# A change to a kernel

A Trainium2 kernel in raw Bass. Each change is traced through the code before it is run; then its result is given, and at the end why.

## The inputs

From the reference program:

~~~python
D_MODEL = 1024
BATCH = 1
SEQ = 1024
DEPTH = 2
GRID_W = 64
CTX_LEN = 256
MLA_HEADS = 8
MLA_NOPE = 64
MLA_ROPE = 32
MLA_V = 64
MLA_QK = MLA_NOPE + MLA_ROPE
MLA_WIDTH = MLA_HEADS * MLA_V
Q_RANK = 256
KV_RANK = 128
SC_WIDTH = 256
SC_K = 3
CF_WIDTH = 256
CF_K = 31
D_MIX = MLA_WIDTH + SC_WIDTH + CF_WIDTH
IN_SPLITS = (Q_RANK, KV_RANK, MLA_ROPE, MLA_WIDTH, SC_WIDTH, SC_WIDTH, SC_WIDTH, SC_WIDTH, 2 * CF_WIDTH, CF_WIDTH)
D_IN = Q_RANK + KV_RANK + MLA_ROPE + MLA_WIDTH + 4 * SC_WIDTH + 3 * CF_WIDTH
ROPE_THETA = 10000.0
Q_BLOCK = 128
EPS = 1e-6
LN_EPS = 1e-5
DEPTH_2 = 1
N_BRANCH = 3
BRANCH_WIDTH = 512
SSM_HEADS = 8
SSM_HEAD_DIM = 64
SSM_INNER = 512
SSM_GROUPS = 2
SSM_STATE = 128
SSM_CONV = 4
SSD_CHUNK = 128
SSM_XBC = SSM_INNER + 2 * SSM_GROUPS * SSM_STATE
SB_HEADS = 4
SB_HEAD_DIM = 128
SB_INNER = 512
SB_BLOCK = 128
GDN_HEADS = 4
GDN_HEAD_DIM = 128
GDN_INNER = 512
GDN_CONV = 4
GDN_CHUNK = 64
MOE_GROUPS = 4
EXPERTS_PER_GROUP = 8
N_EXPERTS = 32
def setup_inputs(seed=0):
    out = dict(first_inputs(seed))
    for name, value in second_inputs(seed + 1).items():
        if name != "x":
            out[name + "_2"] = value
    return out
def setup_inputs(seed=0):
    import zlib
    import numpy as np
    out = dict(_drawn_inputs(seed))
    spreads = {}
    factors = {'ctx': 4.997,
     'q_norm_w': 8.0,
     'kv_norm_w': 8.0,
     'q_head_norm_w': 8.0,
     'k_head_norm_w': 8.0,
     'cf_conv_b': 7.451,
     'cf_ln_w': 8.0,
     'cf_ln_b': 8.0,
     'cf_pw_b': 7.261,
     'b_ada_2': 3.131,
     'norm_mix_2': 8.0,
     'norm_ffn_2': 6.846,
     'ssm_conv_b_2': 33.77,
     'ssm_d_2': 64.0,
     'ssm_norm_2': 8.0,
     'sb_q_norm_2': 8.0,
     'sb_k_norm_2': 8.0,
     'gdn_a_log_2': 2.676,
     'gdn_norm_2': 8.0,
     'b_group_2': 25.211,
     'b_router_2': 8.0}
    for name, (base, spread) in spreads.items():
        noise = np.random.default_rng([zlib.crc32(name.encode()), seed]).standard_normal(out[name].shape)
        drawn = base * np.exp(spread * noise) if base else spread * noise
        out[name] = jnp.asarray(drawn.astype(out[name].dtype))
    for name, factor in factors.items():
        out[name] = (out[name] * factor).astype(out[name].dtype)
    return out
~~~

## The kernel

This version passes the check below. Parts that the changes do not touch are left out, as marked.

~~~python
import collections
from contextlib import ExitStack, contextmanager
import numpy as np
import concourse.bass as bass
from concourse import mybir
ALU = mybir.AluOpType
ACT = mybir.ActivationFunctionType
AX = mybir.AxisListType
F32 = mybir.dt.float32
F32R = mybir.dt.float32r
P = 128
D = 1024
# ... lines 13 to 40 left out
def sbuf(nc, name, shape, dtype):
    return nc.sbuf_tensor(f"{name}_{nc.next_id()}", shape, dtype)
# ... lines 43 to 110 left out
def load_vectors(nc, k, a, o):
    rows, tiles = vector_rows(a)
    k.at = {name: (tile, row) for name, tile, row, _, _, _, _ in rows}
    with ExitStack() as es, stage(nc, "cleared mats_in sel_in rows_in turned copied") as s, nc.Block() as block:
# ... lines 115 to 121 left out
        def _(sp):
            sp.dma_start(k.mats[:, :, :], a.mats).then_inc(s.mats_in, 16)
# ... lines 124 to 168 left out
def weight_ring(nc, name):
    with ExitStack() as es:
        s = es.enter_context(stage(nc, "ring_in0 ring_in1 ring_rounded ring_rest"))
        w = es.enter_context(nc.sbuf_tensor(f"{name}_w_{nc.next_id()}", [P, 2, DK, P], F32, side="right"))
        rest = nc.alloc_sbuf_tensor_at(f"{name}_r_{nc.next_id()}", [P, 2, DK, P], F32R, offset=nc.sbuf_top)
        hi = es.enter_context(nc.sbuf_tensor(f"{name}_hi_{nc.next_id()}", [P, 2, DK, P], F32R, side="right"))
# ... lines 175 to 179 left out
def round_half(nc, ring, act, n):
    c = n % 2
    act.wait_ge(ring.w_in[c], 16 * (n // 2) + 16)
    nc.scalar.activation(ring.hi[:, c, :, :], ring.w[:, c, :, :], ACT.Copy).then_inc(ring.rounded, 1)
def rest_half(nc, ring, eng, n):
    c = n % 2
    eng.wait_ge(ring.rounded, n + 1)
# ... lines 187 to 190 left out
def norm_steps(nc, k, s, norm, ring, tiles):
# ... lines 192 to 195 left out
    summed, fresh = norm.summed, ring.halves == 0
# ... lines 197 to 200 left out
    def sums(pe, i, j):
        n, (t0, w, _) = i * DK + j, blocks[i]
        if i >= 2 and j == 0:
            pe.wait_ge(s.logged, i - 1)
# ... lines 205 to 212 left out
    def scalar(act):
# ... lines 214 to 220 left out
        def take_root(i):
# ... lines 222 to 225 left out
            nc.scalar.activation(log, ps[i % 2][:, 0:w], ACT.Ln, bias=k.eps, scale=1.0 / D).then_inc(s.logged, 1)
            act.wait_ge(s.logged, i + 1)
            if i >= len(root):
                act.wait_ge(s.scaled, (i - len(root) + 1) * DK)
            nc.scalar.activation(r, log, ACT.Exp, scale=-0.5).then_inc(s.rooted, 1)
        def round_chunk(i, j):
# ... lines 232 to 235 left out
            nc.scalar.activation(k.x_r[:, j, t0:t0 + w], k.h[:, j, t0:t0 + w], ACT.Identity,
                                 bias=mod[:, shift_at + j, which:which + 1]).then_inc(s.rounded, 1)
# ... lines 238 to 256 left out
    def vector(dve):
# ... lines 258 to 270 left out
        def take_rest(i, j):
            t0, w, which = blocks[i]
            dve.wait_ge(s.rounded, i * DK + j + 1)
            nc.vector.scalar_tensor_tensor(k.h_r[:, j, t0:t0 + w], k.h[:, j, t0:t0 + w],
                                           mod[:, shift_at + j, which:which + 1], k.x_r[:, j, t0:t0 + w].bitcast(F32),
                                           ALU.add, ALU.subtract).then_inc(s.rest, 1)
        for i in range(len(blocks)):
            dve.wait_ge(s.rooted, i + 1)
# ... lines 279 to 294 left out
def ring_gemm(nc, k, name, ring, parts, blocks, then=None, extra=None, norm=None):
# ... lines 296 to 301 left out
    with ExitStack() as es, stage(nc, names) as s, nc.Block() as block:
# ... lines 303 to 338 left out
        def _(pe):
# ... lines 340 to 343 left out
            def beside_norm():
# ... lines 345 to 347 left out
                for i, (t0, w, _) in enumerate(norm.blocks):
                    here = [b for b in range(nb) if blocks[b][0] + blocks[b][1] == t0 + w]
                    for j in range(DK):
# ... lines 351 to 353 left out
                        for b in here:
                            pe.wait_ge(s.rest, i * DK + j + 1)
# ... lines 356 to 399 left out
def split_gemm(nc, k, name, parts, blocks, extra=None, after=None):
# ... lines 401 to 404 left out
    with ExitStack() as es, stage(nc, names) as s, nc.Block() as block:
        w, rest = es.enter_context(sbuf_views(nc, f"{name}_w", [P, 2, DK, P]))
        hi = es.enter_context(sbuf(nc, f"{name}_hi", [P, 2, DK, P], F32R))
# ... lines 408 to 422 left out
        def _(pool):
            def split(g, slot, part, p, turn):
                for c in range(2):
                    pool.wait_ge(s.rounded, 2 * g + c + 1)
# ... lines 427 to 444 left out
        def _(act):
            act.sem_inc(s.evacuated, per)
            def round_columns(g, c):
                act.wait_ge(w_in[c], 16 * g + 16)
                nc.scalar.activation(hi[:, c, :, :], w[:, c, :, :], ACT.Copy).then_inc(s.rounded, 1)
# ... lines 450 to 555 left out
def conv_branches(nc, k, l, w_in, cf_pw, blocks, u, sc, ring, norm):
# ... lines 557 to 563 left out
    with ExitStack() as es:
# ... lines 565 to 606 left out
        with ExitStack() as es2, stage(nc, names) as s, nc.Block() as block:
            def sb(n, shape):
                return es2.enter_context(sbuf(nc, n, shape, F32))
# ... lines 610 to 653 left out
            def _(act):
# ... lines 655 to 659 left out
                for b in range(nb):
                    r = rt[:, b, 0:w_ids[b]]
                    act.wait_ge(s.spread, b + 1)
                    nc.scalar.activation(r, var[b][:, 0:w_ids[b]], ACT.Ln, bias=k.ln_eps, scale=1.0 / 256)\
                        .then_inc(s.logged, 1)
                for b in range(nb):
                    r = rt[:, b, 0:w_ids[b]]
                    act.wait_ge(s.logged, b + 1)
                    nc.scalar.activation(r, r, ACT.Exp, scale=-0.5).then_inc(s.root, 1)
                for b in range(nb):
                    act.wait_ge(s.normed, 2 * (b + 1))
# ... lines 671 to 674 left out
            def _(dve):
# ... lines 676 to 680 left out
                for b in range(nb):
                    dve.wait_ge(s.root, b + 1)
                    for c in range(2):
                        nc.vector.scalar_tensor_tensor(zb(c, b), zb(c, b), col(k, f"ln_w{l}", c), rt[:, b, 0:w_ids[b]],
                                                       ALU.mult, ALU.mult).then_inc(s.normed, 1)
# ... lines 686 to 703 left out
def norm_groups(nc, k, items):
# ... lines 705 to 708 left out
    with ExitStack() as es, stage(nc, "squared summed logged rooted normed") as s, nc.Block() as block:
# ... lines 710 to 714 left out
        def _(act):
# ... lines 716 to 722 left out
            for i, (chunks, scale) in enumerate(items):
# ... lines 724 to 727 left out
                if i:
                    act.wait_ge(s.rooted, i)
                nc.scalar.activation(lg[:, 0:w], ps[i % 2][:, 0:w], ACT.Ln, bias=k.eps, scale=scale)\
                    .then_inc(s.logged, 1)
                act.wait_ge(s.logged, i + 1)
                if i >= 2:
                    act.wait_ge(s.normed, done[i - 1])
                nc.scalar.activation(rt[i % 2][:, 0:w], lg[:, 0:w], ACT.Exp, scale=-0.5).then_inc(s.rooted, 1)
        @block.tensor
        def _(pe):
            for i, (chunks, _) in enumerate(items):
                if i >= 2:
                    pe.wait_ge(s.logged, i - 1)
# ... lines 741 to 747 left out
        def _(dve):
            for i, (chunks, _) in enumerate(items):
                dve.wait_ge(s.rooted, i + 1)
                for ap, weight in chunks:
                    nc.vector.scalar_tensor_tensor(ap, ap, weight, rt[i % 2][:, 0:ap.shape[1]], ALU.mult, ALU.mult)\
                        .then_inc(s.normed, 1)
def attention(nc, k, a, l, last, cq, ckv, kr, ahead):
# ... lines 755 to 761 left out
    NI, NQ = len(items), len(q_blocks)
# ... lines 763 to 796 left out
    whole, hi, rest = {"q": qt, "k": kt}, {"q": q_hi, "k": k_hi}, {"q": q_rest, "k": k_rest}
    w_head = {x: k.vec[:, k.at[f"{x}_head{l}"][0], k.at[f"{x}_head{l}"][1]:k.at[f"{x}_head{l}"][1] + 1] for x in "qk"}
    names = ("k_in q_in rope_in turned_q lat_squared lat_summed lat_logged lat_rooted normed set_once ident_made kr_made kr_squared kr_step krope_made "
             "v_made v_kept projected squared summed logged rooted rope_step scaled hi_made rest_made "
             "max_scores maxed combined max_row negated scored exped weighed den_logged inverted divided gated "
             "ahead_in0 ahead_in1 added")
    with ExitStack() as es, stage(nc, names) as s, nc.Block() as block:
        def sb(n, shape, dt=F32):
            return es.enter_context(sbuf(nc, n, shape, dt))
# ... lines 806 to 817 left out
        S = [es.enter_context(psum(nc, f"scores{i}", [P, 512], F32)) for i in range(2)]
# ... lines 819 to 859 left out
        def _(pe):
            def project(g, i):
                kind, t0, w = made[i]
                out = J[:, i % 3, 0:w]
                if g == 0:
                    pe.wait_ge(s.normed, normed_by[i + 1])
# ... lines 866 to 884 left out
            def sum_squares(g, i):
                w = made[i][2]
                pe.wait_ge(s.squared, upto(g, i))
                if i >= 1:
                    pe.wait_ge(s.logged, upto(g, i - 1))
# ... lines 890 to 936 left out
            def score(g, n):
# ... lines 938 to 943 left out
                if m >= 2:
                    pe.wait_ge(s.exped, m - 1)
# ... lines 946 to 949 left out
            def weigh(g, n):
# ... lines 951 to 957 left out
                pe.wait_ge(s.exped, m + 1)
                nc.tensor.matmul(O[b % 2][:, 0:w], vp[g // 2 % 2][:, kb, g % 2 * VD:g % 2 * VD + P], pr[m % 3][:, 0:w],
                                 start=kb == 0, stop=kb == nk - 1).then_inc(s.weighed, 1)
# ... lines 961 to 991 left out
        def _(act):
# ... lines 993 to 1002 left out
            def root(g, i):
# ... lines 1004 to 1009 left out
                nc.scalar.activation(r, J[0:QK, 3, 0:made[i][2]], ACT.Ln, bias=k.eps[0:QK, :], scale=1.0 / QK)\
                    .then_inc(s.logged, 1)
                act.wait_ge(s.logged, upto(g, i))
                nc.scalar.activation(r, r, ACT.Exp, scale=-0.5).then_inc(s.rooted, 1)
            def round_made(g, i):
                kind, t0, w = made[i]
                act.wait_ge(s.scaled, upto(g, i))
                nc.scalar.activation(hi[kind][g % 2][0:QK, t0:t0 + w], whole[kind][g % 2][0:QK, t0:t0 + w], ACT.Copy)\
# ... lines 1018 to 1024 left out
            def keep_values(p, n):
                m = min(4, NT - 4 * n)
                act.wait_ge(s.v_made, 3 * p + n + 1)
                if p >= 2:
                    act.wait_ge(s.weighed, 2 * (p - 1) * NI)
# ... lines 1030 to 1043 left out
            def exponential(g, n):
# ... lines 1045 to 1047 left out
                if m >= 3:
                    act.wait_ge(s.weighed, m - 2)
                nc.scalar.activation(pr[m % 3][:, 0:w], S[m % 2][:, 0:w], ACT.Exp, scale=scale).then_inc(s.exped, 1)
            def invert(g, qb):
# ... lines 1052 to 1054 left out
                act.wait_ge(s.weighed, NI * g + done[qb])
# ... lines 1056 to 1069 left out
            def root_latent(i):
# ... lines 1071 to 1077 left out
                if i >= 2:
                    act.wait_ge(s.normed, normed_by[i - 1])
# ... lines 1080 to 1111 left out
        def _(dve):
            step = Chain(dve, s.rope_step)
            def scale_made(g, i):
# ... lines 1115 to 1117 left out
                dve.wait_ge(s.rooted, upto(g, i))
# ... lines 1119 to 1139 left out
            def take_rest(g, i):
# ... lines 1141 to 1143 left out
                nc.vector.tensor_tensor(rest[kind][g % 2][0:QK, t], whole[kind][g % 2][0:QK, t],
                                        hi[kind][g % 2][0:QK, t].bitcast(F32), ALU.subtract).then_inc(s.rest_made, 1)
# ... lines 1146 to 1192 left out
            def scale_latent(i):
                dve.wait_ge(s.lat_rooted, i + 1)
                for ap, weight in latent(i)[0]:
                    nc.vector.scalar_tensor_tensor(ap, ap, weight, lat_root[i % 2][:, 0:made[i][2]], ALU.mult, ALU.mult)\
                        .then_inc(s.normed, 1)
# ... lines 1198 to 1235 left out
def project_residual(nc, k, name, w, src, src_r, blocks, mod, gate_at, kept, sums=None, ahead=None):
# ... lines 1237 to 1241 left out
    names = "w_in0 w_in1 w_in2 w_in3 x_in0 x_in1 x_in2 x_in3 rounded rest w_rounded w_rest split products added summed biased squared totalled"
    with ExitStack() as es, stage(nc, names) as s, nc.Block() as block:
        wt, rest = es.enter_context(sbuf_views(nc, f"{name}_w", [P, 4, DK, P]))
        hi = es.enter_context(sbuf(nc, f"{name}_hi", [P, 4, DK, P], F32R))
# ... lines 1246 to 1278 left out
        def _(pool):
            pool.wait_ge(s.rest, DK)
            for g in range(1, n_pairs):
                for c in range(2):
                    q = place(g, c)
                    pool.wait_ge(w_in[q], 16 * (g // 2) + 16)
                    nc.gpsimd.tensor_tensor(hi[:, q, :, :], wt[:, q, :, :], all_ones(k), ALU.mult).then_inc(s.split, 1)
                    pool.wait_ge(s.split, 4 * (g - 1) + 2 * c + 1)
                    nc.gpsimd.tensor_tensor(rest[:, q, :, :], wt[:, q, :, :], hi[:, q, :, :].bitcast(F32),
                                            ALU.subtract).then_inc(s.split, 1)
# ... lines 1289 to 1292 left out
        def _(pe):
# ... lines 1294 to 1298 left out
            def product(g, t, j):
# ... lines 1300 to 1303 left out
                return split_matmul(nc, ps[t][:, 0:w_], (hi[:, q, j, :], rest[:, q, j, :]),
                                    (k.h_r[:, j, here], src_r[:, j, here]), start=j == 0, stop=j == DK - 1)
            pe.wait_ge(s.w_rest, 2)
            for j in range(DK):
                pe.wait_ge(s.rest, j + 1)
# ... lines 1309 to 1321 left out
        def _(act):
            def round_chunks(chunks):
                for j in chunks:
                    nc.scalar.activation(k.h_r[:, j, 0:total], src[:, j, :], ACT.Copy).then_inc(s.rounded, 1)
            round_chunks(range(early))
            for c in range(2):
                act.wait_ge(w_in[c], 16)
                nc.scalar.activation(hi[:, c, :, :], wt[:, c, :, :], ACT.Copy).then_inc(s.w_rounded, 1)
# ... lines 1330 to 1344 left out
        def _(dve):
            def take_rests(chunks):
                for j in chunks:
                    dve.wait_ge(s.rounded, j + 1)
                    nc.vector.tensor_tensor(src_r[:, j, :], src[:, j, :], k.h_r[:, j, 0:total].bitcast(F32),
                                            ALU.subtract).then_inc(s.rest, 1)
# ... lines 1351 to 1358 left out
            for c in range(2):
                dve.wait_ge(s.w_rounded, c + 1)
                nc.vector.tensor_tensor(rest[:, c, :, :], wt[:, c, :, :], hi[:, c, :, :].bitcast(F32), ALU.subtract)\
# ... lines 1362 to 1423 left out
    summed = nc.alloc_sbuf_tensor_at(f"summed{l}", [P, T1], F32, offset=SUMMED_AT)
# ... lines 1425 to 1446 left out
IDENT, UPTO, BEFORE, NEG_AFTER, NEG_FROM, NEG_ONES, LEVEL0 = range(7)
LEVELS = 7
SUB = 32
N_MATS = LEVEL0 + LEVELS
# ... lines 1451 to 1454 left out
def delta_inputs(nc, k, a, v, ring, summed):
# ... lines 1456 to 1463 left out
    with ExitStack() as es, stage(nc, names) as s, nc.Block() as block:
        def sb(n, shape, dt=F32):
            return es.enter_context(sbuf(nc, n, shape, dt))
# ... lines 1467 to 1507 left out
        def _(pe):
            def product(c, b, j):
                t0, width, _ = X_BLOCKS[b]
                return split_matmul(nc, ps[c * nb + b][:, 0:width], (ring.hi[:, c, j, :], ring.rest[:, c, j, :]),
# ... lines 1512 to 1522 left out
            for i, (t0, w, _) in enumerate(X_NORMS):
                here = [b for b in range(nb) if X_BLOCKS[b][0] + X_BLOCKS[b][1] == t0 + w]
                for j in range(DK):
                    for b in here:
                        pe.wait_ge(s.rest, i * DK + j + 1)
# ... lines 1528 to 1611 left out
        def _(dve):
# ... lines 1613 to 1634 left out
            nc.vector.tensor_tensor(small_rest[:, :, :], small_w[:, :, :], small_hi[:, :, :].bitcast(F32), ALU.subtract)\
# ... lines 1636 to 1653 left out
def delta_prepare(nc, k, v, d):
# ... lines 1655 to 1658 left out
    with ExitStack() as es, stage(nc, names) as s, nc.Block() as block:
        def sb(n, shape):
            return es.enter_context(sbuf(nc, n, shape, F32))
# ... lines 1662 to 1674 left out
        def _(sp):
# ... lines 1676 to 1687 left out
            sp.dma_start(d.diag[:, :, :], d.blocks.rearrange("b n (s t) -> (b n) s t", t=SUB)).then_inc(s.blocks_in, 16)
# ... lines 1689 to 1691 left out
        def _(pe):
# ... lines 1693 to 1705 left out
            nc.tensor.matmul(kt[:, 0, 0:NT2 * H].rearrange("p (c h) -> p c h", h=H), k.mats[:, UPTO, :],
# ... lines 1707 to 1751 left out
        def _(dve):
            def spread(c):
# ... lines 1754 to 1756 left out
                nc.vector.tensor_tensor(ug[c % 2][:, :, :], over_heads(k.mats[:, UPTO, :], H),
# ... lines 1758 to 1760 left out
            def differences(c):
# ... lines 1762 to 1766 left out
                nc.vector.tensor_tensor(x, g_row[:, :, :], over_tokens(gcol[:, c, :], H, P), ALU.subtract).then_inc(s.g_read, 1)
                dve.wait_ge(s.g_read, c + 1)
                nc.vector.tensor_tensor(x, x, over_heads(k.mats[:, NEG_AFTER, :], H), ALU.add).then_inc(s.dec_ready, 1)
# ... lines 1770 to 1803 left out
def invert_blocks(nc, d):
    def program(block, s, walk, prime):
        @block.vector
        def _(dve):
            step = Chain(dve, s.inverse_step)
            n, y, t2, x = d.diag, d.upper, d.terms, d.lower
# ... lines 1810 to 1831 left out
def delta_chunks(nc, k, v, d):
    H = GDN_HEADS
    heads = range(H)
    names = ("state_set x_in0 x_in1 ct5_made ct6_made kbg_made kdc_made y_made ys_kept d_made x0_step x1_step w_made wt_kept "
             "v0_made v_made vn_kept s_made state_made sd_made o_made o_kept")
    with ExitStack() as es, stage(nc, names) as s, nc.Block() as block:
# ... lines 1838 to 1862 left out
        def _(pe):
# ... lines 1864 to 1919 left out
            def outputs(c, some):
                if c and some[0] == 0:
                    pe.wait_ge(s.o_kept, c)
# ... lines 1923 to 1949 left out
        def _(act):
# ... lines 1951 to 1963 left out
            for c in range(NT2):
# ... lines 1965 to 1974 left out
                nc.scalar.activation(v[:, :, here(c)], o_ps[:, :, :], ACT.Copy).then_inc(s.o_kept, 1)
# ... lines 1976 to 1978 left out
        def _(dve):
            def masks(c):
                if c:
                    dve.wait_ge(s.y_made, 2 * c)
                for level, dst, sem in ((5, ct5, s.ct5_made), (6, ct6, s.ct6_made)):
                    nc.vector.tensor_tensor(dst[:, :, :], d.mt[:, c, :, :], over_heads(k.mats[:, LEVEL0 + level, :], H),
# ... lines 1985 to 1995 left out
            def correct32(c):
                dve.wait_ge(s.d_made, 3 * c + 1)
                x = x0[c % 2][:, :, :]
                nc.vector.tensor_tensor(x, x, d0_ps[:, :, :], ALU.subtract).then_inc(s.x0_step, 1)
                correct_t(c, 2, 0)
            def correct_t(c, n, done):
# ... lines 2002 to 2005 left out
                nc.vector.tensor_tensor(x, x, d1_ps[:, :, :], ALU.subtract).then_inc(s.x1_step, 1)
# ... lines 2007 to 2034 left out
def delta_branch(nc, k, a, conv, ring, summed):
# ... lines 2036 to 2040 left out
    with ExitStack() as es:
# ... lines 2042 to 2047 left out
        with ExitStack() as es2:
            def sb(n, shape):
                return es2.enter_context(sbuf(nc, n, shape, F32))
            d.mt, d.kept = sb("gdn_mt", [P, NT2, H, P]), sb("gdn_kept", [P, 3, NT2, H])
            with ExitStack() as es3:
                d.diag, d.upper, d.lower = (es3.enter_context(sbuf(nc, n, [P, SUB, SUB], F32))
# ... lines 2054 to 2066 left out
def stick_breaking(nc, k, a):
# ... lines 2068 to 2071 left out
    NI = len(items)
# ... lines 2073 to 2076 left out
    def last(n):
        return items[n][2] == 0
    def diag(n):
        return items[n][2] >= 4 * items[n][1]
    def col0(n):
        return P * max(items[n][2] - 4 * items[n][1], 0)
    def acc_ops(n):
        return 0 if last(n) else int(diag(n)) + int(not first(n))
    diags = [sum(diag(i) for i in range(n + 1)) for n in range(NI)]
    accs = [sum(acc_ops(i) for i in range(n + 1)) for n in range(NI)]
    def piece_at(n):
        if n < 0 or n >= NI - per_head or n % 3:
# ... lines 2089 to 2100 stand in the diff
        sq, rt, e, att, sp_, acc = ([sb(f"sb_{n}{i}", [P, 512]) for i in range(2)]
                                    for n in ("sq", "rt", "e", "att", "sp", "acc"))
        bank = [es.enter_context(psum(nc, f"sbb{i}", [P, 512], F32)) for i in range(8)]
        out_bank, piece_bank, norm_bank = bank[4:6], bank[6], bank[7]
        v_in = (s.v_in0, s.v_in1, s.v_in2, s.v_in3)
        w_in_sem = (s.q_in, s.k_in)
        def v_raw(j):
            return k.y[:, 4 + j % 4, 0:512]
        def v_rest(j):
            return k.y_r[:, 4 + j % 4, 0:512]
        def v_hi(j):
            return k.y_r[:, 4 + j % 4, 512:1024]
# ... lines 2113 to 2138 left out
        def _(pool):
            for h in range(H):
                for x in range(2):
# ... lines 2142 to 2144 left out
                    nc.gpsimd.tensor_tensor(w_rest(x), w_raw(x), w_hi(x).bitcast(F32), ALU.subtract).then_inc(s.split, 1)
        @block.tensor
        def _(pe):
# ... lines 2148 to 2156 left out
            def project(p):
# ... lines 2158 to 2162 left out
                else:
                    pe.wait_ge(s.normed, p)
# ... lines 2165 to 2168 left out
            def norm_sum(p):
# ... lines 2170 to 2172 left out
                else:
                    pe.wait_ge(s.logged, p - 1 if p < 4 else p)
                nc.tensor.matmul(norm_out(p)[:, :], k.ones[:, :], sq[p % 2][:, :], start=True, stop=True).then_inc(s.summed, 1)
            def product(n):
                h, qb, kb = items[n]
                pe.wait_ge(s.normed, 4 * h + (4 if qb or n % per_head == 3 else 3 if n == 2 else 2))
                if n >= 4:
                    pe.wait_ge(s.exped, n - 3)
                c = col0(n)
                nc.tensor.matmul(bank[n % 4][:, c:512], qk[:, h % 2, 1, kb * P:(kb + 1) * P],
                                 qk[:, h % 2, 0, qb * 512 + c:(qb + 1) * 512],
                                 start=True, stop=False, skip_group_check=True).then_inc(s.z_made, 1)
            def sums(n):
# ... lines 2186 to 2202 stand in the diff
                o, c, v = out_bank[qb], col0(n), vt[:, kb, h * P:(h + 1) * P]
                pe.wait_ge(s.exped, n + 1)
                if first(n):
                    if h:
                        pe.wait_ge(s.o_kept, 2 * (h - 1) + qb + 1)
                    else:
                        pe.wait_ge(s.v_kept, NT2)
                m = nc.tensor.matmul(o[:, c:512], v, att[n % 2][:, c:512], start=first(n), stop=last(n), skip_group_check=True)
                m.then_inc(s.weighed, 1)
            project(0)
            project(1)
            norm_sum(0)
# ... lines 2215 to 2224 left out
                if piece_at(n) is not None:
                    project(piece_at(n))
                sums(n)
                if piece_at(n - 1) is not None:
                    norm_sum(piece_at(n - 1))
                if n:
                    weigh(n - 1)
            weigh(NI - 1)
        @block.scalar
        def _(act):
            nc.scalar.preload_act_table_set(LN_EXP)
            for j in range(DK):
# ... lines 2237 to 2242 stand in the diff
                act.wait_ge(s.v_made, t + 1)
                nc.scalar.activation(vt[:, t, :], bank[t][:, :], ACT.Copy).then_inc(s.v_kept, 1)
            def square(p):
                act.wait_ge(s.projected, p + 1)
                if p >= 2:
                    act.wait_ge(s.summed, p - 1)
                nc.scalar.activation(sq[p % 2][:, :], piece_out(p)[:, :], ACT.Square).then_inc(s.squared, 1)
            def root(p):
                act.wait_ge(s.summed, p + 1)
                if p >= 2:
                    act.wait_ge(s.normed, p - 1)
                nc.scalar.activation(rt[p % 2][:, :], norm_out(p)[:, :], ACT.Ln, bias=k.eps, scale=1.0 / P).then_inc(s.logged, 1)
                act.wait_ge(s.logged, p + 1)
                nc.scalar.activation(rt[p % 2][:, :], rt[p % 2][:, :], ACT.Exp, scale=-0.5).then_inc(s.rooted, 1)
            def soft(n):
                act.wait_ge(s.z_made, n + 1)
                if n >= 2:
                    act.wait_ge(s.softplus, n - 1)
                c = col0(n)
                x = e[n % 2][:, c:512]
                nc.scalar.activation(x, bank[n % 4][:, c:512], ACT.Abs).then_inc(s.absed, 1)
                act.wait_ge(s.absed, n + 1)
# ... lines 2265 to 2270 stand in the diff
                nc.scalar.activation(k.y[:, 4 + h, qb * 512:(qb + 1) * 512], out_bank[qb][:, :], ACT.Copy).then_inc(s.o_kept, 1)
            square(0)
            square(1)
            root(0)
            square(2)
            root(1)
            square(3)
# ... lines 2278 to 2286 stand in the diff
                c = col0(n)
                nc.scalar.activation(att[n % 2][:, c:512], bank[n % 4][:, c:512], ACT.Exp).then_inc(s.exped, 1)
                if piece_at(n) is not None:
                    square(piece_at(n))
                if piece_at(n - 1) is not None:
                    root(piece_at(n - 1))
                if n >= 2 and last(n - 2):
                    keep(n - 2)
            keep(NI - 1)
        @block.vector
        def _(dve):
            nc.vector.tensor_scalar(qs[:, :], col(k, "sb_q"), float(P) ** -0.5, None, ALU.mult).then_inc(s.scaled, 1)
            for j in range(DK):
                dve.wait_ge(s.v_rounded, j + 1)
                nc.vector.tensor_tensor(v_rest(j), v_raw(j), v_hi(j).bitcast(F32), ALU.subtract).then_inc(s.v_rest, 1)
            def norm(p):
                h, i = divmod(p, 4)
                x, b = PIECES[i]
                dve.wait_ge(s.rooted, p + 1)
                nc.vector.scalar_tensor_tensor(qk[:, h % 2, x, b * 512:(b + 1) * 512], piece_out(p)[:, :],
                                               qs[:, :] if x == 0 else col(k, "sb_k"), rt[p % 2][:, :],
                                               ALU.mult, ALU.mult).then_inc(s.normed, 1)
# ... lines 2309 to 2312 left out
            for n in range(NI):
                c = col0(n)
                dve.wait_ge(s.logp, n + 1)
                if n >= 2:
                    dve.wait_ge(s.summed_up, n - 1)
                if n >= 2 and accs[n - 2]:
                    dve.wait_ge(s.acc_step, accs[n - 2])
                o = sp_[n % 2]
                nc.vector.scalar_tensor_tensor(o[:, c:512], bank[n % 4][:, c:512], 0.0, e[n % 2][:, c:512], ALU.max, ALU.add)\
                    .then_inc(s.softplus, 1)
                dve.wait_ge(s.softplus, n + 1)
                if diag(n):
# ... lines 2325 to 2330 stand in the diff
                    if not first(n):
                        dve.wait_ge(s.acc_step, accs[n - 1])
                        ca = c + P if diag(n) else 0
# ... lines 2334 to 2340 stand in the diff
def state_inputs(nc, k, a, xbc_rows):
    w_in = a.w_in_2[0]
    n_conv, n_gate = SSM_CH // 256, SSM_INNER // 256
    steps = 2 * TAPS
    per = 4
    tile_w, row_w = k.at["ssm_w"]
    tile_b, row_b = k.at["ssm_b"]
    n_ch = SSM_CH // P
    with ExitStack() as es:
        xbc = es.enter_context(sbuf(nc, "xbc", [P, n_ch, SEQ], F32))
        ring = es.enter_context(sbuf(nc, "ssm_ring", [P, 2, 2, SEQ], F32))
        def to_ring(p, c, b, ps, slot):
# ... lines 2353 to 2391 left out
def scan_and_merge(nc, k, a, xbc_rows, merged_rows):
    H, G, HD = SSM_HEADS, SSM_GROUPS, SSM_HD
    R = H // G
    BK = 4
# ... lines 2396 to 2402 left out
    names = ("d_in x_in0 x_in1 w_in0 w_in1 split cols_made cols_kept state_set spread rows_made turned pair_made ea_made bt_kept "
             "xdt_made dec_step dec_ready decayed cd_made mt_made xdec_made y_made s_made skipped gated state_scaled state_made "
             "squared norm_made logged rooted normed y_rounded y_rest gates_made branch_made sigmoided multiplied summed "
             "out0 out1 prev_in0 prev_in1")
    with ExitStack() as es:
# ... lines 2408 to 2411 left out
        with ExitStack() as es2, stage(nc, names) as s, nc.Block() as block:
            def sb(n, shape, dt=F32):
                return es2.enter_context(sbuf(nc, n, shape, dt))
# ... lines 2415 to 2427 left out
            w, rest = es2.enter_context(sbuf_views(nc, "merge_w", [P, 2, DK + BK, P]))
            hi = sb("merge_hi", [P, 2, DK + BK, P], F32R)
# ... lines 2430 to 2494 left out
            def _(pool):
                nc.gpsimd.memset(st[:, :, :], 0.0).then_inc(s.state_set, 1)
                for n in range(NS):
# ... lines 2498 to 2501 left out
                    nc.gpsimd.tensor_tensor(hi[:, u, :, :], w[:, u, :, :], over_heads(k.ones[:, :], DK + BK), ALU.mult)\
                        .then_inc(s.split, 1)
                    pool.wait_ge(s.split, 2 * n + 1)
                    nc.gpsimd.tensor_tensor(rest[:, u, :, :], w[:, u, :, :], hi[:, u, :, :].bitcast(F32), ALU.subtract)\
                        .then_inc(s.split, 1)
            @block.tensor
            def _(pe):
                def state_free(c):
                    pe.wait_ge(s.spread, c + 1)
                    if c:
# ... lines 2512 to 2514 left out
                        pe.wait_ge(s.logged, c)
# ... lines 2516 to 2564 left out
                def tile(t):
# ... lines 2566 to 2571 left out
                    for j in range(DK):
                        x = split_matmul(nc, gp[b][:, :], (hi[:, u, j, :], rest[:, u, j, :]), split_h(k, j, X_BLOCKS[b][0], 512),
# ... lines 2574 to 2578 left out
                    for j in range(BK):
                        x = split_matmul(nc, bp[b][:, :].rearrange("p (a t) -> p a t", a=2), (hi[:, u, DK + j, :], rest[:, u, DK + j, :]),
                                         (y_hi(2 * j + b), y_half(k.y_r, i, 2 * j + b)), start=j == 0, stop=j == BK - 1)
                    x.then_inc(s.branch_made, 1)
                nc.tensor.matmul(pair_bank[:, 0:NT2 * H].rearrange("p (c h) -> p c h", h=H), k.mats[:, UPTO, :], k.decay[:, :, 0:H],
# ... lines 2584 to 2596 left out
            def _(act):
                def round_branch(at):
# ... lines 2599 to 2601 left out
                    if i == 0:
                        act.wait_ge(s.normed, 4 * NT2)
# ... lines 2604 to 2630 left out
                def root(c):
                    act.wait_ge(s.norm_made, c + 1)
                    act.wait_ge(s.s_made, c + 1)
                    nc.scalar.activation(rt, norm_ps, ACT.Ln, bias=k.eps, scale=1.0 / 256).then_inc(s.logged, 1)
                    act.wait_ge(s.logged, c + 1)
                    nc.scalar.activation(rt, rt, ACT.Exp, scale=-0.5).then_inc(s.rooted, 1)
# ... lines 2637 to 2658 left out
            def _(dve):
                V = nc.vector
                def branch_rest(at):
                    i = order[at * DK][0]
                    for n in range(2 * BK):
                        dve.wait_ge(s.y_rounded, 2 * BK * at + n + 1)
                        V.tensor_tensor(y_half(k.y_r, i, n), y_half(k.y, i, n), y_hi(n).bitcast(F32), ALU.subtract).then_inc(s.y_rest, 1)
                def spread(c):
# ... lines 2667 to 2669 left out
                    V.tensor_tensor(ua[:, :, :], over_heads(k.mats[:, UPTO, :], H), over_tokens(k.decay[:, c, 0:H], H, P), ALU.mult)\
                        .then_inc(s.spread, 1)
                def decay_parts(c):
# ... lines 2673 to 2681 left out
                    for i in range(2):
                        hs = slice(4 * i, 4 * i + 4)
                        m = V.tensor_tensor(seg[:, hs, :], row_bank[i][:, :].rearrange("p (h t) -> p h t", h=4),
                                            over_tokens(acol[:, c, hs], 4, P), ALU.subtract)
                    m.then_inc(s.dec_step, 1)
                    dve.wait_ge(s.dec_step, c + 1)
                    V.tensor_tensor(seg[:, :, :], seg[:, :, :], over_heads(k.mats[:, NEG_AFTER, :], H), ALU.add).then_inc(s.dec_ready, 1)
# ... lines 2689 to 2698 left out
                    if c:
                        dve.wait_ge(s.s_made, c)
                        dve.wait_ge(s.normed, 4 * c)
# ... lines 2702 to 2726 left out
                def norm(c):
                    dve.wait_ge(s.rooted, c + 1)
                    for j in range(4):
                        y = k.y[:, j, here(c)]
                        V.scalar_tensor_tensor(y, y, col(k, "ssm_norm", j), rt[:, j // 2, :], ALU.mult, ALU.mult).then_inc(s.normed, 1)
# ... lines 2732 to 2778 left out
def ffn_route(nc, k, a, r, mod, shift_at, scale_at):
    T, G, E, NB = NT2, N_GROUPS, PER_GROUP, N_BLOCKS
    CH = 2 * T
    names = ("loaded factored weighted spread0 spread1 kept0 kept1 turned squared rooted rowed shifted stored const_made "
             "raw_made raw_kept logits_made dve_step act_step rounded onehot_ready ranks_made places_ready table_made")
    with ExitStack() as es, stage(nc, names) as s, nc.Block() as block:
        def sb(n, shape, dt=F32):
            return es.enter_context(sbuf(nc, n, shape, dt))
# ... lines 2787 to 2806 left out
        both = sb("both", [P, T, N_EXPERTS], F32R)
# ... lines 2808 to 2860 left out
        def _(pe):
# ... lines 2862 to 2896 left out
            pe.wait_ge(s.rounded, 2)
# ... lines 2898 to 2910 left out
        def _(act):
            step = Chain(act, s.act_step)
            nc.scalar.preload_act_table_set(LN_EXP)
            nc.scalar.activation(before_r[:, :], k.mats[:, BEFORE, :], ACT.Copy).then_inc(s.rounded, 1)
            nc.scalar.activation(ones_r[:, :], k.ones[:, :], ACT.Copy).then_inc(s.rounded, 1)
# ... lines 2916 to 2919 left out
            for t in range(T):
# ... lines 2921 to 2925 left out
                nc.scalar.activation(rt[:, t:t + 1], ss[:, t:t + 1], ACT.Exp, scale=-0.5).then_inc(s.rooted, 1)
# ... lines 2927 to 2933 left out
        def _(dve):
# ... lines 2935 to 2958 left out
            for t in range(T):
                dve.wait_ge(s.rooted, t + 1)
# ... lines 2961 to 2968 left out
            step(V.tensor_tensor(ge[:, :, :], lg[:, :, 0:G], spread(gm, G), ALU.subtract))
# ... lines 2970 to 2978 left out
            step(V.tensor_tensor(m2[:, :], gi[:, :], m1[:, :], ALU.subtract))
# ... lines 2980 to 2998 left out
            step(V.tensor_tensor(nb[:, :], bend[:, :], nb[:, :], ALU.subtract))
            step(V.tensor_tensor(nb[:, :], nb[:, :], experts_iota, ALU.subtract))
# ... lines 3001 to 3043 left out
def experts(nc, k, a, r):
# ... lines 3045 to 3051 left out
    with ExitStack() as es:
        def sb(n, shape, dt=F32):
            return es.enter_context(sbuf(nc, n, shape, dt))
# ... lines 3055 to 3058 left out
        with stage(nc, names) as s, nc.Block() as block:
# ... lines 3060 to 3072 left out
            def weights(u, p, rest):
                plain, view = (r.wg[u], r.wg_r[u]) if p < 4 else (r.wu[u], r.wu_r[u])
                return (view if rest else plain)[:, 2 * (p % 4):2 * (p % 4) + 2, :]
# ... lines 3076 to 3252 left out
            def _(dve):
                def take_rest(b, u, p):
                    dve.wait_ge(s.w_hi, count(b, PIECES, p + 1))
                    nc.vector.tensor_tensor(weights(u, p, True), weights(u, p, False), w_hi[:, p % RING, :, :].bitcast(F32),
                                            ALU.subtract).then_inc(s.w_rest, 1)
                def rest_x(b):
                    for half in range(2):
                        dve.wait_ge(s.x_hi, count(b, 2, half + 1))
                        chunks = slice(4 * half, 4 * half + 4)
                        nc.vector.tensor_tensor(x_rest[:, chunks, :], xp[half][:, :, :], x_hi[:, chunks, :].bitcast(F32),
                                                ALU.subtract).then_inc(s.x_rest, 1)
# ... lines 3264 to 3299 left out
def combine(nc, k, r, mod, gate_at, out):
    HELD = 4
    names = "spread_ready spread_made spread_kept in0 in1 in2 in3 weighed turned dve_step out_ready out0 out1"
    with ExitStack() as es, stage(nc, names) as s, nc.Block() as block:
        def sb(n, shape):
            return es.enter_context(sbuf(nc, n, shape, F32))
# ... lines 3306 to 3332 left out
        def _(act):
# ... lines 3334 to 3336 left out
            for t in range(NT2):
                first = y[t % HELD][:, 0, :]
                act.wait_ge(rows_in[t % HELD], 16 * (t // HELD + 1))
                nc.scalar.activation(first, first, ACT.Copy, scale=r.weight[:, 0, t:t + 1]).then_inc(s.weighed, 1)
        @block.vector
        def _(dve):
# ... lines 3343 to 3347 left out
            for t in range(NT2):
# ... lines 3349 to 3351 left out
                dve.wait_ge(s.weighed, t + 1)
# ... lines 3353 to 3371 left out
        def sb(n, shape, dt=F32):
            return es.enter_context(sbuf(nc, n, shape, dt))
# ... lines 3374 to 3400 left out
CONSTS = ["mats", "iotas", "rope", "sel", "sb_mask"]
def shape_constants():
    n = np.arange(P)
    s, t = n[:, None], n[None, :]
    mats = np.zeros((P, N_MATS, P), np.float32)
    mats[:, IDENT] = s == t
    mats[:, UPTO] = s <= t
    mats[:, BEFORE] = s < t
    mats[:, NEG_AFTER] = np.where(s > t, -1e30, 0.0)
    mats[:, NEG_FROM] = -(s >= t).astype(np.float32)
    mats[:, NEG_ONES] = -1.0
    for lev in range(LEVELS):
        b = 1 << lev
        mats[:, LEVEL0 + lev] = (s // (2 * b) == t // (2 * b)) & (s // b % 2 == 0) & (t // b % 2 == 1)
# ... lines 3415 to 3439 left out
    return {"mats": mats, "iotas": iotas, "rope": rope, "sel": sel, "sb_mask": sb_mask}
def program(nc, a, out):
    k = named()
    with ExitStack() as es:
        def sb(n, shape):
            return es.enter_context(sbuf(nc, n, shape, F32))
        k.ones = sb("ones", [P, P])
        k.mats = sb("mats", [P, N_MATS, P])
        k.ident = k.mats[:, IDENT, :]
# ... lines 3449 to 3480 left out
~~~

## The check

Each version is built for the chip and then run in the instruction-level simulator with its race detector on. The run must end, and the outputs must be finite and agree with the reference within bounds. A version can fail by a data race, a semaphore race, a deadlock, NaN or inf, wrong values, a read of memory that it has not written, or a refusal by the build. The simulator fills memory that was never written with NaN and refuses most reads of bytes that still belong to an earlier tile.

## Change 1, to the kernel above

~~~diff
--- before.py
+++ after.py
@@ -2089,12 +2089,14 @@
             return None
         return 4 + 4 * (n // per_head) + n % per_head // 3
     names = ("v_in0 v_in1 v_in2 v_in3 q_in k_in mask_in rounded scaled v_rounded v_rest v_used v_made v_kept split projected squared "
-             "summed logged rooted normed z_made absed expneg logp softplus masked summed_up exped weighed acc_step o_kept")
+             "summed logged rooted normed z_made absed expneg logp softplus masked summed_up exped weighed acc_step o_kept sp_rounded sp_rest")
     with ExitStack() as es, stage(nc, names) as s, nc.Block() as block:
         def sb(n, shape, dt=F32):
             return es.enter_context(sbuf(nc, n, shape, dt))
         mask = sb("sb_mask", [P, 2, P])
         mask_r, ident_r = sb("mask_r", [P, P], F32R), sb("ident_r", [P, P], F32R)
+        neg_from_r = sb("neg_from_r", [P, P], F32R)
+        sp_hi, sp_rest = ([sb(f"sb_sp_{n}{i}", [P, 512], F32R) for i in range(2)] for n in ("hi", "rest"))
         qs = sb("sb_qs", [P, 1])
         qk = sb("sb_qk", [P, 2, 2, SEQ])
         vt = sb("sb_v", [P, NT2, H * P])
@@ -2186,17 +2188,17 @@
                 o, c = bank[n % 4], col0(n)
                 if diag(n):
                     if n == 0:
-                        pe.wait_ge(s.rounded, 2)
-                    pe.wait_ge(s.masked, diags[n])
+                        pe.wait_ge(s.rounded, 3)
                     nc.tensor.matmul(o[:, c:c + P], ident_r[:, :], mask_r[:, :], start=False, stop=False, skip_group_check=True)
-                else:
-                    pe.wait_ge(s.softplus, n + 1)
                 if not first(n):
                     pe.wait_ge(s.acc_step, accs[n - 1])
                     ca = c + P if diag(n) else 0
                     nc.tensor.matmul(o[:, ca:512], k.mats[:, NEG_ONES, :], acc[(n - 1) % 2][:, ca:512], start=False, stop=False,
                                      skip_group_check=True)
-                nc.tensor.matmul(o[:, c:512], k.mats[:, NEG_FROM, :], sp_[n % 2][:, c:512], start=False, stop=True,
+                pe.wait_ge(s.sp_rest, n + 1)
+                nc.tensor.matmul(o[:, c:512], neg_from_r[:, :], sp_rest[n % 2][:, c:512], start=False, stop=False,
+                                 skip_group_check=True)
+                nc.tensor.matmul(o[:, c:512], neg_from_r[:, :], sp_hi[n % 2][:, c:512], start=False, stop=True,
                                  skip_group_check=True).then_inc(s.summed_up, 1)
             def weigh(n):
                 h, qb, kb = items[n]
@@ -2237,6 +2239,7 @@
                 act.wait_ge(v_in[j % 4], 16 * (j // 4 + 1))
                 nc.scalar.activation(v_hi(j), v_raw(j), ACT.Copy).then_inc(s.v_rounded, 1)
             nc.scalar.activation(ident_r[:, :], k.ident, ACT.Copy).then_inc(s.rounded, 1)
+            nc.scalar.activation(neg_from_r[:, :], k.mats[:, NEG_FROM, :], ACT.Copy).then_inc(s.rounded, 1)
             act.wait_ge(s.mask_in, 16)
             nc.scalar.activation(mask_r[:, :], mask[:, 1, :], ACT.Copy).then_inc(s.rounded, 1)
             for t in range(NT2):
@@ -2265,6 +2268,14 @@
                 nc.scalar.activation(x, x, ACT.Exp, scale=-1.0).then_inc(s.expneg, 1)
                 act.wait_ge(s.expneg, n + 1)
                 nc.scalar.activation(x, x, ACT.Ln, bias=1.0).then_inc(s.logp, 1)
+            def round_soft(n):
+                c = col0(n)
+                act.wait_ge(s.softplus, n + 1)
+                if diag(n):
+                    act.wait_ge(s.masked, diags[n])
+                if n >= 2:
+                    act.wait_ge(s.summed_up, n - 1)
+                nc.scalar.activation(sp_hi[n % 2][:, c:512], sp_[n % 2][:, c:512], ACT.Copy).then_inc(s.sp_rounded, 1)
             def keep(n):
                 h, qb, _ = items[n]
                 act.wait_ge(s.weighed, n + 1)
@@ -2278,9 +2289,11 @@
             root(2)
             soft(0)
             root(3)
+            round_soft(0)
             for n in range(NI):
                 if n + 1 < NI:
                     soft(n + 1)
+                    round_soft(n + 1)
                 act.wait_ge(s.summed_up, n + 1)
                 if n >= 2:
                     act.wait_ge(s.weighed, n - 1)
@@ -2325,6 +2338,11 @@
                     nc.vector.tensor_tensor(o[:, c:c + P], o[:, c:c + P], mask[:, 0, :], ALU.mult).then_inc(s.masked, 1)
                 if n == 0:
                     norm(3)
+                if diag(n):
+                    dve.wait_ge(s.masked, diags[n])
+                dve.wait_ge(s.sp_rounded, n + 1)
+                nc.vector.tensor_tensor(sp_rest[n % 2][:, c:512], o[:, c:512], sp_hi[n % 2][:, c:512].bitcast(F32),
+                                        ALU.subtract).then_inc(s.sp_rest, 1)
                 if not last(n):
                     if n >= 2:
                         dve.wait_ge(s.summed_up, n)
@@ -2334,7 +2352,6 @@
                         nc.vector.tensor_tensor(acc[n % 2][:, ca:512], acc[(n - 1) % 2][:, ca:512], o[:, ca:512], ALU.add)\
                             .then_inc(s.acc_step, 1)
                     if diag(n):
-                        dve.wait_ge(s.masked, diags[n])
                         nc.vector.tensor_copy(acc[n % 2][:, c:c + P], o[:, c:c + P]).then_inc(s.acc_step, 1)
                 if piece_at(n - 2) is not None:
                     norm(piece_at(n - 2))
~~~

### Trace

1. Hunks in order.
   - Hunk 1 adds semaphores `sp_rounded` and `sp_rest`, the tile `neg_from_r` (512 bytes a partition), and two each of `sp_hi` and `sp_rest` (4 × 2048 bytes).
   - Hunk 2 alters PE `sums`. `rounded` goes from 2 to 3, the waits on `masked` and `softplus` go, a wait on `sp_rest` comes later, and the fp32 matmul becomes two F32R matmuls into `bank[n % 4]`.
   - Hunk 3 adds an ACT copy of `NEG_FROM`, which increments `rounded`.
   - Hunk 4 adds ACT `round_soft`, which writes `sp_hi[n % 2]`.
   - Hunk 5 calls it after `root(3)` and after each `soft(n + 1)`.
   - Hunk 6 adds the DVE subtraction into `sp_rest[n % 2]`, behind `masked` and `sp_rounded`.
   - Hunk 7 removes the later `masked` wait, which hunk 6 moved up.

2. Space and names. Growth is 8704 bytes a partition. The total of live tiles in this stage cannot be formed because their lines are partly left out. Nothing printed shows an overflow. The two semaphore names go into `names`, which `stage` receives.

3. Operands of the new matmuls. `neg_from_r` and both halves are F32R SBUF tiles written by ACT Copy or DVE subtract, the same pattern as `mask_r` and `v_rest`. The output `o[:, c:512]` is at most 512 fp32 columns, one bank. DVE reads two SBUF inputs that both start at partition 0, so quadrants match. These are legal.

4. `rounded`. Its printed increments are ident, neg_from and mask, all from ACT: 1, 2, 3. Does `pe.wait_ge(s.rounded, 3)` cover all three? Yes. It is waited at n = 0, and later trips come after it on PE, so `neg_from_r` is written before its first read.

5. Who writes `sp_hi` and `sp_rest` before PE reads them? `round_soft(n)` waits `softplus >= n + 1` and, on a diagonal item, `masked >= diags[n]`. DVE then waits `sp_rounded >= n + 1`, subtracts and increments `sp_rest`. PE waits `sp_rest >= n + 1` before both new matmuls. The chain is complete for the two halves.

6. Reuse of those slots. `round_soft(2)` overwrites `sp_hi[0]` after `summed_up >= 1`, which is PE finishing `sums(0)`, itself behind `sp_rest >= 1` and so behind DVE's read. DVE writes `sp_rest[0]` at n = 2 after `summed_up >= n - 1` = 1. Overwriting `sp_[0]` at n = 2 uses the same wait, which implies ACT's read through `sp_rounded`. Every reader is covered.

7. Deadlock at the start. ACT runs `soft(0)`, `root(3)`, `round_soft(0)`. DVE at n = 0 makes softplus, masks, runs `norm(3)` (needs `rooted` 4, issued by ACT before `round_soft(0)`), then waits `sp_rounded` 1. `round_soft(0)` needs `softplus` 1 and `masked` 1, both earlier on DVE. No cycle there.

8. Deadlock in a middle trip. At ACT trip n, `round_soft(n + 1)` needs DVE to reach softplus of n + 1, hence to finish trip n. That trip's last piece is `norm(piece_at(n - 2))`, whose root is at ACT trip n - 1. It also needs `summed_up >= n`, from `sums(n - 1)`, which needs `sp_rest` n from DVE trip n - 1. All are earlier. In the last trip the `n + 1 < NI` guard skips both calls, and `round_soft(NI - 1)` was made the trip before. No cycle is found. The PE lines 2215 to 2224 are left out, but `soft(n + 1)` precedes the wait on `summed_up` n + 1 in the old code too.

9. The removed PE waits. Formerly on a diagonal item PE waited `masked >= diags[n]` before the mask matmul. That wait did two jobs: it guarded `sp_`, and it held PE back from writing `bank[n % 4]` until others had read the raw scores. The readers are ACT, `nc.scalar.activation(x, bank[n % 4][:, c:512], ACT.Abs)`, and DVE, `scalar_tensor_tensor(o[:, c:512], bank[n % 4][:, c:512], 0.0, e[n % 2][:, c:512], ALU.max, ALU.add)`. The new `sp_rest` wait would do the second job only if it stood before every write into the bank. It stands after two: the mask matmul `nc.tensor.matmul(o[:, c:c + P], ident_r[:, :], mask_r[:, :], start=False, ...)` and the `NEG_ONES` matmul.

10. Is n = 0 ordered by something else? PE waits `rounded` 3, set early. Before `sums(0)`, `piece_at(0)` is 4 (0 % 3 is 0), and `project(4)` appears to take the branch `pe.wait_ge(s.normed, p)`, so `normed >= 4`, which `norm(3)` supplies after DVE waited on softplus 0. The n = 0 item is probably ordered by that.

11. Run n = 1. The items of head 0, query block 0 go down from kb 3 to `last` at kb 0 (n = 3), so n = 1 has kb = 2, which is diagonal, with c = 256 and bank 1. `piece_at(1)` is None because 1 % 3 is nonzero, so `project` adds no wait. PE has passed `sums(0)`, which shows only `sp_rest >= 1`, DVE trip 0. A `product(2)` ahead of it would wait `normed >= 3`, also old. `weigh(0)` comes after `sums(1)`. The branch `if n == 0` is skipped. So the mask matmul writes bank 1, columns 256 to 383, with no wait at all on softplus 1.

12. What must DVE still do for item 1? After incrementing `sp_rest` to 1 it does trip 0's accumulator work, then waits `logp >= 2`, then reads bank 1 columns 256 to 511. Nothing makes PE wait for that read. ACT's Abs of item 1 is likewise unordered with the PE write: it follows `z_made` 2, and PE never waits on `absed` or `logp`. The following `acc_step >= accs[0]` = 1 wait stands after the mask matmul, and even it is met in DVE trip 0, before softplus 1. So the `NEG_ONES` matmul into columns 384 to 511 is unordered too.

13. Does the hardware order it? The Trainium skill's PSUM page says a TensorE write against a ScalarE or VectorE read of one bank and quadrant at once raises a collision, and that the chip does not arbitrate. Separate engines order only through semaphores. Non-diagonal items, from query block 1, have the same gap: their `softplus` wait went too, and `acc_step >= accs[n - 1]` precedes softplus n on DVE.

14. Weighing. The new halves, their reuse and the wait graph hold, and space is unsettled but not visibly short. The fault is certain in the order relation: PE's mask matmul of item 1 and the DVE and ACT reads of bank 1 have nothing between them. Wrong softplus values could follow on some schedules, but the unordered pair exists on all of them and should be met first. The forecast is a data race reported in the stick-breaking stage.

Verdict before the run: it fails with a data race (chance of passing: 4 in 100).

### Result

The version failed with a data race.

~~~text
PsumBankConflict: PSUM bank conflict (core 0): PE WRITE(sbb1_18560) and the earlier Activation READ(sbb1_18560) both use PSUM bank 1, partitions 0-31, and nothing orders them: the earlier instruction is Activation instruction #1506 and engine PE is only synchronized with Activation instructions through #1505.
Prior Instruction I-19874 : ACT Activation wait:S[z_made]>=2 out=[dt.float32@sb_e1_18552_set+256:[[512, 128], [1, 256]]] in=[dt.float32@sbb1_18560_set+256:[[512, 128], [1, 256]], 0, 1, 0] func=ActivationFunctionType.Abs  update:S[absed]++1
Current Instruction I-18987 :  PE Matmult out=[dt.float32@sbb1_18560_set+256:[[512, 128], [1, 128]]] in=[dt.float32r@mask_r_18537_set:[[128, 128], [1, 128]], dt.float32r@ident_r_18538_set:[[128, 128], [1, 128]]] start_tensor_calc=False stop_tensor_calc=False tile_size=(128, 128) tile_position=(0, 0) 
~~~

## Trying a fix

Steps 11 and 12 found this: the message's PE write is item 1's mask matmul, its ACT read the Abs behind `z_made` 2 (#1506; PE is synchronized through #1505). PE needs `softplus >= n + 1` before `sums` first writes the bank, on every item.

~~~diff
--- before.py
+++ after.py
@@ -2187,4 +2187,5 @@
             def sums(n):
                 o, c = bank[n % 4], col0(n)
+                pe.wait_ge(s.softplus, n + 1)
                 if diag(n):
                     if n == 0:
~~~

DVE increments `softplus` after its own bank read, which waited `logp`, itself behind Abs on ACT. One wait therefore orders both readers before every PE write in `sums`. It adds no cycle, since DVE reaches `softplus` n + 1 before the `sp_rest` n + 1 that PE already awaits. The later `sp_rest` wait still guards the halves. The remaining risk is a second fault in the left-out PE lines, which looks small. Chance of passing: 91 in 100.

The patched version passed the check.

The run confirms that one wait at the head of `sums` is enough for the check; the patched version was not run on a chip. The patch cures the fault: ACT's Abs and DVE's read both come before PE's writes in `sums`. It keeps every tile, semaphore and F32R matmul of the change, and the mask matmul still need not wait for `masked`. The printed lines show no other place to mend.

## Why change 1 failed

The rule that decides the case is on the Trainium skill's PSUM page: a TensorE write and a ScalarE or VectorE read of one bank and quadrant at once collide, and the hardware does not arbitrate. Before the change, the `masked` wait on diagonal items and the `softplus` wait on the others kept PE out of the bank.

A run on a chip in which the two overlap could end with error 1004 and wrong reads. That is not run.

The trace in hindsight. The forecast was right, and the cause was the real one. Steps 9, 11 and 12 decided it, and they hold. Step 10 rested on a partly left-out branch of `project` and said "probably"; the message, naming item 1 first, fits it. Step 8 leaned partly on left-out PE lines. The patched version settles the doubts about space and deadlock for this check, since it keeps all the added tiles and semaphores and passes. The second gap, named in steps 12 and 13, the `NEG_ONES` write and non-diagonal items, is closed in the patched version by the same wait; no run met that gap alone.

To carry over. When a wait is moved later because its named data is now guarded elsewhere, list every access between its old and new place, and check whether the old wait alone kept those accesses off memory, or off a PSUM bank and quadrant, that another engine was still using.
